# A change to a kernel

A Trainium2 kernel in raw Bass. Each change is traced through the code before it is run; then its result is given, and at the end why.

## The inputs

From the reference program:

~~~python
D_MODEL = 1024
BATCH = 1
SEQ = 512
DEPTH = 2
CHUNK = 64
Q_BLOCK = 128
HEAD_DIM = 64
N_HEADS_DIFF = 4
DIFF_V_DIM = 2 * HEAD_DIM
N_HEADS_SB = 8
N_HEADS_FOX = 8
W_DIFF = N_HEADS_DIFF * DIFF_V_DIM
W_SB = N_HEADS_SB * HEAD_DIM
W_FOX = N_HEADS_FOX * HEAD_DIM
D_MIX = W_DIFF + W_SB + W_FOX
ROT_DIM = HEAD_DIM // 4
ROPE_THETA = 500000.0
NORM_EPS = 1e-6
IN_SPLITS = [W_DIFF, W_DIFF, W_DIFF, W_DIFF,
             W_SB, W_SB, W_SB, W_SB,
             W_FOX, W_FOX, W_FOX, W_FOX,
             N_HEADS_FOX]
D_IN = sum(IN_SPLITS)
GRID_W = 64
CTX_LEN = 256
N_MIXERS = 4
EPS = 1e-6
NEG_INF = -1e30
F32 = jnp.float32
HY_ORDER = 2
HY_SHORT = 3
HY_EMB = 33
HY_FFN = 64
HY_FAST_DECAY = 0.3
HY_SLOW_DECAY = 1.5
HY_TARGET = 1e-2
HY_SHIFT = 0.05
SW_HQ = 16
SW_HKV = 4
SW_REP = SW_HQ // SW_HKV
SW_HD = 64
SW_WINDOW = 128
SW_BLOCK = SW_WINDOW
ROPE_BASE = 10000.0
GD_H = 8
GD_DK = 128
GD_DV = 128
GD_QK = GD_H * GD_DK
GD_V = GD_H * GD_DV
GD_CONV = 3
GD_CHUNK = 64
def setup_inputs(seed=0):
    out = dict(first_inputs(seed))
    for name, value in second_inputs(seed + 1).items():
        if name != "x":
            out[name + "_2"] = value
    return out
def setup_inputs(seed=0):
    import zlib
    import numpy as np
    out = dict(_drawn_inputs(seed))
    spreads = {}
    factors = {'diff_subln': 3.566,
     'ctx_2': 4.753,
     'ada_b_2': 3.944,
     'norm1_w_2': 8.0,
     'norm2_w_2': 39.707,
     'final_norm_w_2': 8.675,
     'hy_b_in_2': 7.938,
     'hy_short_b_2': 7.566,
     'hy_ffn_b1_2': 5.915,
     'hy_ffn_b2_2': 4.331,
     'hy_sin_freq_2': 8.0,
     'hy_b_out_2': 64.0,
     'sw_sink_2': 8.0}
    for name, (base, spread) in spreads.items():
        noise = np.random.default_rng([zlib.crc32(name.encode()), seed]).standard_normal(out[name].shape)
        drawn = base * np.exp(spread * noise) if base else spread * noise
        out[name] = jnp.asarray(drawn.astype(out[name].dtype))
    for name, factor in factors.items():
        out[name] = (out[name] * factor).astype(out[name].dtype)
    return out
~~~

## The kernel

This version passes the check below. Parts that the changes do not touch are left out, as marked.

~~~python
from contextlib import ExitStack
import math
import numpy as np
import concourse.bass as bass
from concourse import mybir
F32 = mybir.dt.float32
BF16 = mybir.dt.bfloat16
U32 = mybir.dt.uint32
ALU = mybir.AluOpType
ACT = mybir.ActivationFunctionType
AX_X = mybir.AxisListType.X
P = 128
# ... lines 13 to 16 left out
DEPTH = 2
# ... lines 18 to 20 left out
N_EXP = 16
# ... lines 22 to 31 left out
    at = 0
# ... lines 33 to 90 left out
    def __init__(self, at=0):
        self.at = at
# ... lines 93 to 108 left out
        self.last = None
# ... lines 110 to 113 left out
        self.last = (self.sems[sem], self.counts[sem])
# ... lines 115 to 123 left out
    A.counts = {}
    A.last = None
# ... lines 126 to 141 left out
def build(nc, a, out):
    with ExitStack() as ctx:
# ... lines 144 to 163 left out
        ID_, ON_, GV_, LV_, LS_, MOD_ = (total.take(P), total.take(P), total.take(N_GV), total.take(N_LV),
                                         total.take(DEPTH * N_LV), total.take(2 * 96))
# ... lines 166 to 201 left out
        def mod(layer, which, k, side):
            at = MOD_ + layer * 96 + (which * KD + k) * 2 + side
# ... lines 204 to 211 left out
        class Stream:
            def __init__(self, e):
                self.e, self.n = e, 0
            def load(self, src):
# ... lines 216 to 218 left out
                if self.n in (DEPTH * N_HYB + 4, DEPTH * N_HYB + 5):
                    self.e.wait_ge(S["mod_used"], DEPTH * MOD_SLOTS)
# ... lines 221 to 241 left out
        MOD_SLOTS = 24
        MOD_FIRST = 20
        H_PHASES = 3
        HY_SLOTS = [12 + 4 * (T // P // 2), 12 + 4 * (TC // P // 2) + 2 * 4]
        PHASES_TO_SWA = 1 + DEPTH * H_PHASES + 4 + 2
        SLOT_OPEN = {s: PHASES_TO_SWA + (1 if s == WSLOTS else 2 if s < WSLOTS + 7 else 3) for s in range(WSLOTS, WSLOTS + XSLOTS)}
        BEFORE_FIRST = DEPTH * N_HYB + sum(HY_SLOTS)
        FIRST_RING = [(BEFORE_FIRST + i) % WSLOTS for i in range(WSLOTS)] + list(range(WSLOTS + 2, WSLOTS + 7)) + [LATE, WSLOTS + 1]
        FIRST_OPEN = PHASES_TO_SWA - 2
        PLACE = [n % 4 for n in range(DEPTH * N_HYB)] + [n % WSLOTS for n in range(DEPTH * N_HYB, BEFORE_FIRST)]
# ... lines 252 to 257 left out
        for s_ in range(WSLOTS, WSLOTS + XSLOTS + 1):
            first_open = FIRST_OPEN + (1 if s_ in (LATE, WSLOTS + 1) else 0)
            for begin, phase_ in ((BEFORE_FIRST, first_open), (BEFORE_LAST, SLOT_OPEN.get(s_))):
                here = [n for n in range(begin, begin + 12 * N_EXP) if PLACE[n] == s_]
                if here:
                    OPENED[here[0]] = phase_
        LANDED, FREED, seen = [], [], {}
        for n, s_ in enumerate(PLACE):
# ... lines 266 to 270 left out
        def sp_load_x(e):
            for i, sem in enumerate(X_IN):
                e.dma_start(XT[:, 2 * i:2 * i + 2, :], a["x"][:, 2 * i:2 * i + 2, :]).then_inc(S[sem], 16)
        def act_setup(A):
            e = A.e
            loads = [(v(ID_, P), a["k_ident"]), (v(GV_, N_GV), a["k_gvec"]), (v(LS_, DEPTH * N_LV), a["k_lvec"])]
# ... lines 277 to 280 left out
            for i, sem in enumerate(X_IN):
# ... lines 282 to 285 left out
        def dve_setup(A):
# ... lines 287 to 290 left out
            for i, sem in enumerate(X_IN):
# ... lines 292 to 308 left out
        def act_norm(A, src, sq, rs, n, bank, turn, loads=(), summed=False):
# ... lines 310 to 323 left out
        def pe_sums(bank, x, start, stop, at=0):
# ... lines 325 to 330 left out
        def pe_spread(A, rs, n, banks, at=0):
            rows = P // (n // P)
            for g, bank in enumerate(banks):
# ... lines 334 to 336 left out
        def spread(banks, at=0):
# ... lines 338 to 340 left out
        def pe_norm(A, sq, rs, n, bank, turn, banks=None):
# ... lines 342 to 377 left out
        SEVEN = [4 * c + t for c in (1, 3, 4, 5, 7, 8, 9, 11) for t in (0, 2)]
        SEVEN_V = [4 * c for c in (2, 6, 10)]
        BLOCKS = sorted(SEVEN + SEVEN_V)
        HWHO = ["seven" if j // 2 * 2 in SEVEN or j // 4 * 4 in SEVEN_V else "dve" if (w == "v" or t % 2) else "act" for j, (_, w, t) in enumerate(HK)]
# ... lines 382 to 393 left out
        for l in range(DEPTH):
            units = []
            for j in range(len(HK)):
                units += products_of(j) if j in BLOCKS else [(j, 0, 0)] if HWHO[l][j] != "seven" else []
            bank_of = {unit: n % 7 for n, unit in enumerate(units[2 * l:])}
# ... lines 399 to 401 left out
            SAME_BANK.append({unit: [x for x in units[:n] if bank_of[x] == bank_of[unit]][-1:] for n, unit in enumerate(units)})
        ALL_PRODUCTS = [unit for j in BLOCKS for unit in products_of(j)]
        PRODUCT_NO = {unit: n + 1 for n, unit in enumerate(ALL_PRODUCTS)}
        COPIED_NO = {unit: n + 1 for n, unit in enumerate(x for x in ALL_PRODUCTS if x[1] == 0)}
        READ_NO = {unit: n + 1 for n, unit in enumerate(x for x in ALL_PRODUCTS if x[1])}
# ... lines 407 to 410 left out
        def bank_taken(l, unit):
            for x in SAME_BANK[l][unit]:
                if x[0] not in BLOCKS:
                    return [hyb_written(l, x[0])]
                return [(S["product_read"], READ_NO[x]) if x[1] else (S["copied"], COPIED_NO[x])]
            return []
        def seven(l, unit):
            return ps[:, UNIT_BANK[l][unit], 0:256]
        def wide_quarter(s, i, j):
            return Wc[s][:, 4 * j:4 * j + 4, 256 * i:256 * i + 256]
        def quarter(s, t, i, j):
            return Wc[s][:, 4 * j:4 * j + 4, (t + i) * P:(t + i + 1) * P]
        def right(i, j):
            return HTL[:, 4 * i:4 * i + 4, 256 * j:256 * j + 256]
        def left(pair, i):
            return LEFT[(4 * pair + i) % 6]
        def pool_hyb_proj(A, l):
            gp = nc.gpsimd.tensor_tensor
            def made(out, x, y, op, sem):
                if A.last:
                    A.e.wait_ge(*A.last)
                gp(out, x, y, op).then_inc(A.mark(sem), 1)
            A.last, A.counts = None, {}
            A.e.wait_ge(S["h_ready"], KD)
            made(RIGHT[0], right(0, 1), right(0, 0), ALU.subtract, "data_folded")
            made(RIGHT[1], right(1, 1), RIGHT[0], ALU.subtract, "data_folded")
            made(RIGHT[2], right(1, 1), right(0, 1), ALU.subtract, "data_folded")
            made(RIGHT[3], right(1, 0), RIGHT[1], ALU.subtract, "data_folded")
            free = [0] * 6
            for j in BLOCKS:
                n, t = l * N_HYB + j // 4 * 2, j % 4
                for half in range(2):
                    A.e.wait_ge(S[f"w_in{PLACE[n + half]}"], LANDED[n + half])
                s = PLACE[n]
                if j in SEVEN_V:
                    x, places = [WIDE_LEFT[i] for i in (1, 2, 0, 2)], ((2, 3), (4, 5), (0, 1), (4, 5))
                    w = lambda i, k: wide_quarter(s, i, k)
                else:
                    pair = SEVEN.index(j)
                    x, places = [left(pair, i) for i in range(4)], [((4 * pair + i) % 6,) for i in range(4)]
                    w = lambda i, k: quarter(s, t, i, k)
                SUMS = ((w(1, 0), w(1, 1), ALU.add, 2), (x[0], w(0, 0), ALU.subtract, 1),
                        (w(0, 0), w(1, 0), ALU.subtract, 3), (w(0, 1), x[1], ALU.subtract, 5))
                for i, (one, two, op, product) in enumerate(SUMS):
                    until = max(free[place] for place in places[i])
                    if until:
                        A.e.wait_ge(S["product"], until)
                    made(x[i], one, two, op, "filter_folded")
                    for place in places[i]:
                        free[place] = PRODUCT_NO[j, product, 1 if j in SEVEN_V else 0]
        def pe_seven(A, l, j, s):
            first = 4 * BLOCKS.index(j)
            if j in SEVEN_V:
                SL = [WIDE_LEFT[i] for i in (1, 2, 0, 2)]
                w = lambda i, k: wide_quarter(s, i, k)
            else:
                SL = [left(SEVEN.index(j), i) for i in range(4)]
                w = lambda i, k: quarter(s, j % 4, i, k)
            PRODUCTS = ((w(0, 0), right(0, 0), 0), (SL[1], RIGHT[1], 2), (SL[0], RIGHT[0], 0), (SL[2], RIGHT[2], 3),
                        (w(0, 1), right(1, 0), 0), (SL[3], right(1, 1), 4), (w(1, 1), RIGHT[3], 0))
            for unit in products_of(j):
                _, i, u = unit
                x, y, folded = PRODUCTS[i]
                for sem, count in bank_taken(l, unit):
                    A.e.wait_ge(sem, count)
                if folded and u == 0:
                    A.e.wait_ge(S["filter_folded"], first + folded)
                if j == BLOCKS[0] and i == 1:
                    A.e.wait_ge(S["data_folded"], 4)
                for k in range(4):
                    if j in SEVEN_V:
                        m = mm(seven(l, unit), y[:, k, u * P:(u + 1) * P], x[:, k, :], start=(k == 0), stop=(k == 3))
                    else:
                        m = mm(seven(l, unit), x[:, k, :], y[:, k, :], start=(k == 0), stop=(k == 3))
                    if unit == (j, 0, 0) and j % 4 == 0 and k == 0:
                        m.then_inc(S["w_used"], 2)
                m.then_inc(A.mark("product"), 1)
        def corners(j, u):
            if j in SEVEN_V:
                tiles = hyb_dest(j + u), hyb_dest(j + 2 + u)
                return [[tile[:, 256 * i:256 * i + 256] for tile in tiles] for i in range(2)]
            return [[hyb_dest(j + i)[:, 256 * k:256 * k + 256] for k in range(2)] for i in range(2)]
        def act_seven(A, l, j):
            for unit in products_of(j):
# ... lines 495 to 500 stand in the diff
                for x in (hyb_dest(j), hyb_dest(j + 1)):
                    act(x, x, fn, scale=scale).then_inc(A.mark(), 1)
        def dve_seven(A, l, j):
            def add(out, unit, x, sem="product_read"):
                A.e.wait_ge(S["product"], PRODUCT_NO[unit])
                tt(out, seven(l, unit), x, ALU.add).then_inc(A.mark(sem), 1)
            for unit in products_of(j):
                _, i, u = unit
                C = corners(j, u)
                if i == 1:
                    A.e.wait_ge(S["copied"], COPIED_NO[j, 0, u])
                    add(C[1][0], unit, C[0][0])
                if i == 2:
                    if u == 0:
                        A.e.wait_ge(S["product_read"], READ_NO[j, 1, 1 if j in SEVEN_V else 0])
                    add(C[0][1], unit, C[1][0])
                if i == 3:
                    if u == 0:
                        A.e.wait_ge(S["product_read"], READ_NO[j, 2, 1 if j in SEVEN_V else 0])
                    add(C[1][1], unit, C[0][1], None)
                    add(C[1][0], unit, C[1][0])
                if i == 4:
                    add(C[0][0], unit, C[0][0])
                if i == 5:
                    add(C[0][1], unit, C[0][1])
                if i == 6:
                    if u == 0:
                        A.e.wait_ge(S["product_read"], READ_NO[j, 5, 1 if j in SEVEN_V else 0])
                    add(C[1][0], unit, C[1][0])
                if j in SEVEN_V:
                    if u == 1 and i in (2, 3, 4):
                        yield
                elif i == 3:
                    yield
        def hyb_dest(j):
            kind, w, t = HK[j]
            return {"q": QT, "k": KT, "g": GT, "v": VN}[w][:, kind * 4 + t, :]
        NORM_BANKS = ((3, 4, 5, 6), (1, 2, 3, 4))
        def pe_hyb_proj(A, st, l):
            if l:
                s = st.get()
                for k in range(KD):
                    m = mm(ps[:, EARLY_BANKS[1], :], Wc[s][:, k, P:2 * P], EARLY[:, k, :], start=(k == 0), stop=(k == KD - 1))
                    if k == 2:
                        A.e.wait_ge(S["inverted"], 1)
                        pe_spread(A, RS, T, NORM_BANKS[1])
                m.then_inc(A.mark("psum_full"), 1)
            else:
                A.e.wait_ge(S["inverted"], 1)
                pe_spread(A, RS, T, NORM_BANKS[0])
            for j in range(2 * l, len(HK)):
                if j % 4 == 0:
                    s = st.get()
                if HWHO[l][j] == "seven":
                    if j in BLOCKS:
                        pe_seven(A, l, j, s)
                    if j == 28:
                        pe_lambda(A)
                    if j % 4 == 3 and j < len(HK) - 1:
                        st.next()
                    continue
                for sem, count in bank_taken(l, (j, 0, 0)):
                    A.e.wait_ge(sem, count)
                if l and j == 3:
                    A.e.wait_ge(S["dve_out"], 2)
                kind, w, t = HK[j]
                bank = hyb_bank(l, j)
                for k in range(KD):
                    if j == 2 * l:
                        A.e.wait_ge(S["h_ready"], k + 1)
                    m = mm(ps[:, bank, :], Wc[s][:, k, t * P:(t + 1) * P], HTL[:, k, :], start=(k == 0), stop=(k == KD - 1))
                    if k == 0 and j % 4 == 0 and j:
                        m.then_inc(S["w_used"], 2)
                m.then_inc(A.mark("psum_full"), 1)
                if j == 3:
                    A.e.wait_ge(S["const2_in"], 16)
                    for k in range(KD):
                        r = 32 * (k % 4)
                        m = mm(ps[r:r + 8, 7, :], WFF[:, k, :], HTL[:, k, :], start=(k < 4), stop=(k >= 4))
                    m.then_inc(A.mark("f_ready"), 1)
                if j % 4 == 3 and j < len(HK) - 1:
                    st.next()
            st.done(A)
            end_phase(A)
        def pe_lambda(A):
# ... lines 586 to 592 stand in the diff
            if products[l] is None:
                A.e.wait_ge(S["m_ready"], 1)
            if b % 2 == 0 and z == 0:
                A.e.wait_ge(S[f"mod_in{slot % 2}"], 16 * (slot // 2 + 1))
            w = Wm[slot % 2][:, b % 2, :]
            again = (layer, b, z + 1) in MOD_OPS
            if again and products[l]:
                A.e.wait_ge(*products[l])
            stt(PRODUCT if again else w, w, 1.0, C_ROWS[:, z, :], ALU.mult, ALU.mult, accum_out=mod(layer, b // KD, b % KD, z))\
                .then_inc(S["mod_used"] if b % 2 and not again else A.mark(), 1)
            if again:
                products[l] = A.last
        def dve_mod_bias(A):
            A.e.wait_ge(S["mod_used"], DEPTH * MOD_SLOTS)
            for layer in range(DEPTH):
                at = LS_ + layer * N_LV + LAYER_COLS["ada_b"][0]
                for z, n in ((0, 48), (1, 48 if layer == 0 else 16)):
                    x = v(MOD_ + layer * 96, 48, 2)[:, 0:n, z]
                    tt(x, x, M[:, at:at + n], ALU.add).then_inc(A.mark(), 1)
        SQ = v(QT_, KD, 512)
        RS = v(TMP_, 512)
        def act_hyb_proj(A, l):
            e = A.e
            act_root(A, RS[:, 0:P], ps[:, 7, 0:P], D)
            wff = a["w_ff"][bass.ds(l, 1)].rearrange("o p n -> (o p) n")
            e.dma_start(v(WFF_, KD * 8), wff).then_inc(S["const2_in"], 16)
            for dst, src in ((v(CT_, 1024), a["k_rope"]), (v(TMP_ + 512, 512), a["k_masks"])):
                e.dma_start(dst, src).then_inc(S["const_in"], 16)
            e.dma_start(v(VN_ + 8 * 512, WCH), a["c_rows"]).then_inc(S["i_ready"], 16)
            for j in range(len(HK)):
                if j == 2:
                    A.e.wait_ge(S["i_ready"], 16)
                    act(v(VN_ + 8 * 512, WCH), v(VN_ + 8 * 512, WCH), ACT.Silu).then_inc(A.mark("m_ready"), 1)
                if j in BLOCKS:
                    act_seven(A, l, j)
                elif HWHO[l][j] == "act":
                    A.e.wait_ge(S["psum_full"], hyb_full(l, j))
                    fn = {"g": ACT.Silu}.get(HK[j][1], ACT.Copy)
                    act(hyb_dest(j), ps[:, hyb_bank(l, j), :], fn, scale=0.125 if HK[j][1] == "q" else 1.0)\
# ... lines 632 to 637 stand in the diff
                if j == 11:
                    FT = SMALLROW
                    A.e.wait_ge(S["b_ready"], 1)
                    act(FT[1], FT[1], ACT.Exp, scale=-1.0).then_inc(A.mark(), 1)
                    A.e.wait_ge(*A.last)
                    act(FT[1], FT[1], ACT.Ln, bias=MISC[0:8, 1:2]).then_inc(A.mark("c_ready"), 1)
            A.e.wait_ge(S["const_in"], 32)
            end_phase(A)
        def dve_forget_arguments(A):
            FT = SMALLROW
            A.e.wait_ge(S["f_ready"], 1)
            ts(FT[0], ps[0:8, 7, :], lv("f_bias", p=8), None, ALU.add).then_inc(A.mark(), 1)
            A.e.wait_ge(*A.last)
            for r in (32, 64, 96):
                tt(FT[0], ps[r:r + 8, 7, :], FT[0], ALU.add).then_inc(A.mark(), 1)
                A.e.wait_ge(*A.last)
            ts(FT[1], FT[0], -1.0, None, ALU.mult).then_inc(A.mark(), 1)
            A.e.wait_ge(*A.last)
            tt(FT[1], FT[1], FT[0], ALU.max).then_inc(A.mark("b_ready"), 1)
            ts(FT[0], FT[0], 0.0, None, ALU.min).then_inc(A.mark(), 1)
            A.e.wait_ge(*A.last)
        def dve_forget_sums(A):
            FT = SMALLROW
            A.e.wait_ge(S["c_ready"], 1)
            tt(FT[0], FT[0], FT[1], ALU.subtract).then_inc(A.mark(), 1)
            nc.vector.memset(M[:, BIAS_:BIAS_ + 256], 0.0).then_inc(A.mark(), 1)
            tt(HOT, IDENT[:, 0:8], IDENT[:, 32:40], ALU.add).then_inc(A.mark(), 1)
            A.e.wait_ge(*A.last)
            tt(HOT, HOT, IDENT[:, 64:72], ALU.add).then_inc(A.mark(), 1)
            nc.vector.tensor_tensor_scan(FT[1], one_col[0:8].to_broadcast([8, 512]), FT[0], 0.0, ALU.mult, ALU.subtract).then_inc(A.mark(), 1)
            A.e.wait_ge(*A.last)
            nc.vector.tensor_copy(HOTS, HOT.unsqueeze(2).to_broadcast([P, 8, P])).then_inc(A.mark(), 1)
            nc.vector.tensor_copy(BIAS[0:8], FT[1]).then_inc(A.mark(), 1)
            A.e.wait_ge(*A.last)
            tt(FT[0], FT[1], BIAS[0:8], ALU.subtract).then_inc(A.mark(), 1)
            A.e.wait_ge(*A.last)
            nc.vector.tensor_copy(TB, FT[0]).then_inc(A.mark(), 1)
            A.e.wait_ge(*A.last)
            tt(FT[0], FT[0], TB, ALU.subtract).then_inc(A.mark(), 1)
            nc.vector.tensor_copy(BIAS[32:40], TB).then_inc(A.mark(), 1)
            A.e.wait_ge(*A.last)
            nc.vector.tensor_copy(BIAS[64:72], FT[0]).then_inc(A.mark(), 1)
        SMALLROW = [v(TMP_, 512, p=8), v(TMP_ + 512, 512, p=8)]
        def dve_hyb_proj(A, l):
            LSV = v(LS_, DEPTH, N_LV)
            nc.vector.tensor_copy(v(LV_, N_LV), LSV[:, bass.ds(l, 1), :].rearrange("p o n -> p (o n)")).then_inc(A.mark(), 1)
            dve_invert(A, RS, 1)
            A.e.wait_ge(S["spread"], 1)
            for k in range(KD):
                stt(blocks(HTL[:, k, :]), blocks(XT[:, k, :]), lv("g_pre", k), spread(NORM_BANKS[l]), ALU.mult, ALU.mult).then_inc(A.mark("h_ready"), 1)
            A.e.wait_ge(S["const_in"], 32)
            nc.vector.tensor_copy(half_words(MASK_, 4 * P), v(TMP_ + 512, 512)).then_inc(A.mark(), 1)
            tt(SMALL[:, 0:1], lv("lam_vec", 0), lv("lam_vec", 1), ALU.mult).then_inc(A.mark(), 1)
            tt(SMALL[:, 1:2], lv("lam_vec", 2), lv("lam_vec", 3), ALU.mult).then_inc(A.mark(), 1)
            tt(SMALL[:, 8:9], lv("subln"), lv("one_minus"), ALU.mult).then_inc(A.mark(), 1)
            for j in range(len(HK)):
                if j in BLOCKS:
                    steps = dve_seven(A, l, j)
                    next(steps)
                elif HWHO[l][j] == "seven":
                    next(steps, None)
                elif HWHO[l][j] == "dve":
                    out = ps[:, hyb_bank(l, j), :]
                    if hyb_full(l, j):
                        A.e.wait_ge(S["psum_full"], hyb_full(l, j))
                    if j < 2 * l:
                        if j == 0:
                            nc.vector.tensor_copy(blocks(ROOTS), spread(NORM_BANKS[l])).then_inc(A.mark(), 1)
                            A.e.wait_ge(*A.last)
                        ins = stt(hyb_dest(j), out, 0.125, ROOTS, ALU.mult, ALU.mult)
                    elif HK[j][1] == "q":
                        ins = ts(hyb_dest(j), out, 0.125, None, ALU.mult)
                    else:
                        ins = nc.vector.tensor_copy(hyb_dest(j), out)
                    ins.then_inc(A.mark("dve_out"), 1)
                if j == 7:
                    dve_forget_arguments(A)
# ... lines 715 to 722 stand in the diff
                        dve_mod_bias(A)
                    dve_forget_sums(A)
            A.e.wait_ge(S["a_ready"], 1)
            tt(SMALL[:, 4:5], SMALL[:, 3:4], SMALL[:, 2:3], ALU.subtract).then_inc(A.mark(), 1)
            A.e.wait_ge(*A.last)
            tt(SMALL[:, 5:6], SMALL[:, 4:5], lv("lam_init"), ALU.subtract).then_inc(A.mark(), 1)
            end_phase(A)
        def rope_tile(r):
            return (QT, KT)[r // 4][:, r % 4, :]
        def half_swaps(dst, src):
            return [(dst[r:r + 32], src[r ^ 32:(r ^ 32) + 32]) for r in (0, 32, 64, 96)]
        def act_rope(A, l, r):
            if r:
                A.e.wait_ge(S["g_ready"], r)
            A.e.wait_ge(*hyb_written(l, r))
            for n, (dst, src) in enumerate(half_swaps(RT, rope_tile(r))):
                act(dst, src, ACT.Copy).then_inc(A.mark("e_ready" if n == 3 else None), 1)
        def dve_rope(A, r):
            x = rope_tile(r)
            A.e.wait_ge(S["e_ready"], r + 1)
            tt(RT, RT, ROPE[:, 1, :], ALU.mult).then_inc(A.mark(), 1)
            tt(x, x, ROPE[:, 0, :], ALU.mult).then_inc(A.mark(), 1)
            A.e.wait_ge(*A.last)
            tt(x, x, RT, ALU.add).then_inc(A.mark("g_ready"), 1)
        RT = v(GT_ + 11 * 512, 512)
        HEADS = [(kind, pair) for kind in range(3) for pair in range(4)]
        UN = [(kind, pair, i) for kind, pair in HEADS for i in range(NQ)]
        LAG = 3
        def weights_t(hh):
            if HEADS[hh][0] == 0:
                return v(HT_ + hh % 2 * 2048, 1, 2048)
            if hh % 2 == 0:
                return v(HT_, 2, 2048)
            return v(KT_, (VN_ - KT_) // 2048 + 1, 2048)[:, ::(VN_ - KT_) // 2048, :]
        def pe_attn(A):
            for s in range(len(UN) + LAG):
                if s < len(UN):
                    kind, pair, i = UN[s]
                    if s >= 2:
                        A.e.wait_ge(S["probs"], s - 1)
                    kw = (i + 1) * P
                    b0 = 2 * (s % 2)
                    tile = 4 * kind + pair
                    for c in range(2):
                        r = 64 * c
                        mm(ps[:, b0 + c, 0:kw], QT[r:r + 64, tile, i * P:kw], KT[r:r + 64, tile, 0:kw], start=True, stop=False)
                    if kind == 2:
                        for c in range(2):
                            mm(ps[:, b0 + c, 0:kw], HOTS[0:72, 2 * pair + c, :], BIAS[0:72, 0:kw], start=False, stop=False)
                    for c in range(2):
                        m = mm(ps[:, b0 + c, i * P:kw], IDB, MASK[:, kind, :], start=False, stop=True)
                    m.then_inc(A.mark("scores"), 1)
                if s >= LAG:
                    u = s - LAG
                    kind, pair, i = UN[u]
                    done = u - 1 if kind == 0 else u
                    if done > 0:
                        A.e.wait_ge(S["turned_out"], done)
                    A.e.wait_ge(S["weights"], u + 1)
                    lo = 512 - (i + 1) * P if kind == 1 else 0
                    for c in range(1 if kind == 0 else 2):
                        bank = 4 + (u % 2 if kind == 0 else c)
                        for j in range(i + 1):
                            m = tr(ps[:, bank, j * P:(j + 1) * P], P_SETS[u % 4][:, c, lo + j * P:lo + (j + 1) * P], IDENT)
                    m.then_inc(A.mark("turned"), 1)
                    if i == 0 and u > 0:
                        pe_pv(A, u // NQ - 1)
            pe_pv(A, len(HEADS) - 1)
            end_phase(A)
        def pe_pv(A, hh):
            kind, pair = HEADS[hh]
            A.e.wait_ge(S["turned_out"], NQ * (hh + 1))
            if hh >= 2:
                A.e.wait_ge(S["o_out"], hh - 1)
            wt = weights_t(hh)
            wide = P if kind == 0 else 64
            for j in range(NQ):
                for c in range(P // wide):
                    col = pair * P + c * wide
                    m = mm(ps[c * wide:(c + 1) * wide, 6 + hh % 2, j * P:T], VN[:, kind * 4 + j, col:col + wide],
# ... lines 803 to 891 left out
        def pe_hyb_out(A, st, l):
            slot = [st.get(), st.get(2)]
            early = [(n, b) for half in (4, 0) for n in range(2) for b in range(half, half + 4)]
            for n, b in early + [(2, b) for b in range(KD)]:
# ... lines 896 to 898 left out
                if (n, b) == (2, 0):
                    st.next(4)
                    slot.append(st.get())
                for k in range(4):
                    m = mm(ps[:, b, :], Wr[slot[n]][:, k, b * P:(b + 1) * P], GT[:, 4 * c + k, :],
# ... lines 904 to 925 left out
            if l + 1 < DEPTH:
                s = st.get()
            for k in range(KD):
                A.e.wait_ge(S["squares"], 4 + KD + k + 1)
                m = pe_sums(7, SQ[:, k, :], k == 0, k == KD - 1)
                if l + 1 < DEPTH:
# ... lines 932 to 948 left out
        def act_hyb_out(A, l):
            if l == DEPTH - 1:
# ... lines 951 to 962 left out
            for k in range(KD):
                A.e.wait_ge(S["b_ready"], k + 1)
                act(SQ[:, k, :], XT[:, k, :], ACT.Square).then_inc(A.mark("squares"), 1)
                if l + 1 < DEPTH:
                    gain = LS_ + (l + 1) * N_LV + LAYER_COLS["g_pre"][0] + k
                    act(EARLY[:, k, :], XT[:, k, :], ACT.Copy, scale=M[:, gain:gain + 1]).then_inc(A.mark("f_ready"), 1)
            if l == DEPTH - 1:
# ... lines 970 to 996 left out
        def act_mod_norm(A, n, sq, rs, layer, which, turn, bank=7, loads=(), summed=False):
            L, X, H = side(n)
            act_norm(A, X, sq, rs, L, bank, turn, loads, summed)
            for k in range(KD):
                A.e.wait_ge(S["scaled"], (turn - 1) * KD + k + 1)
                act(H[:, k, :], H[:, k, :], ACT.Identity, bias=mod(layer, which, k, n)).then_inc(A.mark("h_ready"), 1)
        def dve_mod_norm(A, n, sq, rs, layer, which, norm, turn, banks, summed=False):
            L, X, H = side(n)
            sc = v(MOD_ + layer * 96, 48, 2)[:, (which + 1) * KD:(which + 2) * KD, n]
# ... lines 1006 to 1008 left out
            stt(g, sc, 1.0, gv(norm, layer * KD, KD), ALU.add, ALU.mult).then_inc(A.mark(), 1)
# ... lines 1010 to 1054 left out
        def window_slot(e, y, n, j):
            at = DEPTH * N_HYB + sum(HY_SLOTS[:y.n]) + 12 + n * y.ne + j
            e.wait_ge(S[f"w_in{PLACE[at]}"], LANDED[at])
            return v(SLOT_AT[PLACE[at]], 4, 512)
        def load_filter_out(e, sem, n, at=0):
# ... lines 1060 to 1064 left out
        def pe_filter(A, y, j, m, bank, at=0):
# ... lines 1066 to 1071 left out
        def dve_filter(A, y, n, j, done, bank, biased=None):
# ... lines 1073 to 1167 left out
        def dve_hy_a(A, y):
            L = y.L
            dve_mod_norm(A, y.n, v(KS_, KD, L), v(y.Q_, L), 0, 0, "norm1", 1, y.norm_banks, summed=not y.n)
            if y.n:
                for z, out_bias in enumerate((OUT_BIAS, OUT_BIAS_C)):
# ... lines 1173 to 1383 left out
        CX_AT = DEPTH * N_HYB + HY_SLOTS[0] + 12
# ... lines 1385 to 1609 left out
        SEL_, HNC_, KEPT_, IO_ = em.take(2 * 1280), em.take(2 * 1024), em.take(1024), em.take(T)
# ... lines 1611 to 1615 left out
        assert DEPTH * N_LV >= 48
# ... lines 1617 to 1626 left out
        GROUP = 4
        AUX_ENGINE = {"x": "act", "xc": "act", "g": "act", "i": "dve", "y": "dve", "yc": "dve"}
        OUTER_BANKS = (3, 0, 1, 2)
        class Moe:
            def __init__(s, layer):
                s.layer = layer
                s.ctx = layer == 0
# ... lines 1634 to 1671 left out
            def chosen(s, n, t, lo, hi):
                if s.ctx:
                    at, first, last = SEL_ + lo // GROUP % 2 * 1280, lo % GROUP, (hi - 1) % GROUP + 1
                    if n:
                        return v(at + 1024, 2, GROUP * CAP_C)[:, t, first * CAP_C:last * CAP_C]
                    return v(at, 4, GROUP * CAP_L)[:, t, first * CAP_L:last * CAP_L]
                x = v(s.SEL_ + lo // 2 % 2 * 512, 4, 2 * CAP_L)
                return x[:, t, lo % 2 * CAP_L:(hi - 1) % 2 * CAP_L + CAP_L]
            def shift(s, k, n):
                return 0.0 if s.ctx else mod(s.layer, 3, k, n)
# ... lines 1682 to 1685 left out
            def plan(s):
                inner = (2, 3, 6) if s.ctx else (2, 3, 4, 5, 6)
                for i in range(4):
                    s.put("first", OUTER_BANKS, "xc" if s.ctx else "x", 0, i)
                if s.ctx:
                    s.put("first", OUTER_BANKS, "i", 1)
# ... lines 1692 to 1730 left out
        def dve_top(A, m_, n, row, turn, done, after_rounds=None, after_count=None):
# ... lines 1732 to 1789 left out
        def pe_gate_shift(A, m_):
            for z in m_.sides:
                for k in range(KD):
                    m = mm(ps[:, 4, 32 * z:32 * z + 32], mod(m_.layer, 3, k, z).to_broadcast([P, P]), m_.RTR[:, k, :],
# ... lines 1794 to 1815 left out
        def pe_gate_rows(A, z, groups, done):
            H = side(z)[2]
            for i, (t, half) in enumerate(groups):
# ... lines 1819 to 1840 left out
        def act_gate_rows(A, m_, z, groups, done):
            HN = m_.side(z)[3]
            A.e.wait_ge(S["e_ready"], z + 1)
            for i, (t, half) in enumerate(groups):
# ... lines 1845 to 1848 left out
        def dve_gate_gain(A, m_):
            for z in m_.sides:
                scale = v(MOD_ + 96 * m_.layer, 48, 2)[:, 4 * KD:5 * KD, z]
                stt(GAINS[z], scale, 1.0, gv("norm2", m_.layer * KD, KD), ALU.add, ALU.mult).then_inc(A.mark("k_ready"), 1)
# ... lines 1853 to 1986 left out
        def act_first_gate(A, m_):
            e = A.e
            e.dma_start(m_.RTR, a["router"][m_.layer].rearrange("p (k n) -> p k n", n=32)).then_inc(S["const_in"], 16)
# ... lines 1990 to 2170 left out
        def act_second_gate(A, m_):
            H = side(0)[2]
            e = A.e
            e.dma_start(m_.RTR, a["router"][m_.layer].rearrange("p (k n) -> p k n", n=32)).then_inc(S["const_in"], 16)
# ... lines 2175 to 2280 left out
        def dve_aux(A, m_, spot):
            for n in m_.spots.get(spot, ()):
# ... lines 2283 to 2288 left out
                if kind == "y":
                    stt(XT[:, j, :], ps[:, bank, :], mod(m_.layer, 5, j, 0), XT[:, j, :], ALU.mult, ALU.add)\
# ... lines 2291 to 2304 left out
                else:
                    for d in range(2):
                        k = 2 * j + d
                        stt(CT[:, k, :], ps[:, bank, 256 * d:256 * d + 256], mod(m_.layer, 5, k, 1), CT[:, k, :], ALU.mult, ALU.add)\
# ... lines 2309 to 2312 left out
        def pe_moe_d(A, m_, st):
            pe_aux(A, m_, "first")
# ... lines 2315 to 2354 left out
        def pe_moe_both(A, m_, st):
# ... lines 2356 to 2380 left out
            pe_aux(A, m_, "first")
# ... lines 2382 to 2442 left out
        def act_moe_d(A, m_):
# ... lines 2444 to 2459 left out
            act_aux(A, m_, "first")
# ... lines 2461 to 2478 left out
        def dve_moe_d(A, m_):
# ... lines 2480 to 2518 left out
            if m_.ctx:
                select(1)
                dve_aux(A, m_, "first")
# ... lines 2522 to 2570 left out
        def act_sw_a(A):
# ... lines 2572 to 2578 left out
            for j, (w, n, t) in enumerate(SWT):
                if j % 2 == 0:
                    A.e.wait_ge(S["psum_full"], j + 1)
                    for i, (dst, src, sc) in enumerate(sw_dests(j)):
# ... lines 2583 to 2600 left out
        def pe_sw_a(A, st):
            pe_norm(A, SQW(T), v(RT2_, T), T, 7, 1, SW_BANKS[0])
            for j, (w, n, t) in enumerate(SWT):
# ... lines 2604 to 2632 left out
        def dve_sw_a(A):
# ... lines 2634 to 2641 left out
            for j in range(len(SWT)):
                if j % 2:
                    A.e.wait_ge(S["psum_full"], j + 1)
                    for i, (dst, src, sc) in enumerate(sw_dests(j)):
# ... lines 2646 to 2652 left out
        def act_sw_rope(A, r):
# ... lines 2654 to 2657 left out
            for n, (dst, x) in enumerate(half_swaps(SW_SWAP[r % 2], SW_ROPE[r])):
# ... lines 2659 to 2688 left out
        TURN_AT = {x: n for n, x in enumerate(TURNS)}
# ... lines 2690 to 2699 left out
        def pe_sw_c(A):
            for s in range(len(SU) + SLAG):
# ... lines 2702 to 2718 left out
                if s < len(SU):
# ... lines 2720 to 2722 left out
                    masked = [(x, 3 if kb < i else 2) for x, kb in enumerate(window(i)) if kb != i]
# ... lines 2724 to 2792 left out
                        nc.vector.tensor_copy(OS[64 * rp:64 * rp + 64, 2 * g:2 * g + 2, i * P:(i + 1) * P], src[:, :, rp, :])\
                            .then_inc(A.mark("o_out" if h and rp else None), 1)
            for s in range(len(SU) + SLAG):
                if s < len(SU):
                    g, i, rp = SU[s]
                    wd = 640 if wide(s) else 512
                    at = 2 * (s % 4)
                    nm, sink = MISC[:, 32 + at:34 + at], MISC[:, 80 + 4 * g + 2 * rp:82 + 4 * g + 2 * rp]
                    A.e.wait_ge(S["scores"], s + 1)
                    both = score_cols(s, 0, 0, 1536).rearrange("p (c n) -> p c n", c=2)[:, :, 0:wd]
                    nc.vector.tensor_reduce(nm, both, AX_X, ALU.max, negate=True).then_inc(A.mark(), 1)
                    A.e.wait_ge(*A.last)
                    tt(nm, nm, sink, ALU.min).then_inc(A.mark(), 1)
                    A.e.wait_ge(*A.last)
                    tt(MISC[:, 48 + at:50 + at], nm, sink, ALU.subtract).then_inc(A.mark("maxima"), 1)
                if 1 <= s <= len(SU):
                    u = s - 1
                    wd = 640 if wide(u) else 512
                    at = 2 * (u % 4)
                    A.e.wait_ge(S["probs"], u + 1)
                    sm = MISC[:, 40 + at:42 + at]
                    tt(sm, sm, MISC[:, 48 + at:50 + at], ALU.add).then_inc(A.mark(), 1)
                    A.e.wait_ge(*A.last)
                    nc.vector.reciprocal(sm, sm).then_inc(A.mark(), 1)
                    A.e.wait_ge(*A.last)
                    for c in range(2):
                        x = PW[u % 4][:, c, 0:wd]
                        ts(x, x, sm[:, c:c + 1], None, ALU.mult).then_inc(A.mark("weights" if c else None), 1)
                u = s - SLAG
                if u >= 4 and u % 4 == 0:
                    evac_o(u // 4 - 1)
            evac_o(len(SU) // 4 - 1)
            end_phase(A)
        FINAL_SQ, FINAL_RS = v(HN1_, KD, T), v(XS1_, P)
        def pe_final(A):
            for k in range(KD):
                A.e.wait_ge(S["squares"], k + 1)
                m = pe_sums(7, FINAL_SQ[:, k, :], k == 0, k == KD - 1)
            m.then_inc(A.mark("stat"), 1)
            A.e.wait_ge(S["inverted"], 1)
            pe_spread(A, FINAL_RS, T, GATE_SPREAD, P)
        def act_final(A, m_):
            act_load_root(A)
            for k in range(KD):
                A.e.wait_ge(*m_.evacuated(m_.jobs.index(("y", N_EXP // 2 - 1, k))))
                act(FINAL_SQ[:, k, :], XT[:, k, :], ACT.Square).then_inc(A.mark("squares"), 1)
            A.e.wait_ge(S["stat"], 1)
            act_root(A, FINAL_RS, ps[:, 7, 0:P], D)
            for k in range(0, KD, 2):
                A.e.wait_ge(S["scaled"], k + 1)
                A.e.dma_start(out[:, k, :], HTL[:, k, :]).then_inc(S["stored"], 16)
            A.e.wait_ge(S["stored"], 16 * KD)
        def sp_final(e):
            for k in range(1, KD, 2):
                e.wait_ge(S["scaled"], k + 1)
                e.dma_start(out[:, k, :], HTL[:, k, :]).then_inc(S["stored"], 16)
            e.wait_ge(S["stored"], 16 * KD)
        def dve_final(A):
            dve_invert(A, FINAL_RS, 1)
            A.e.wait_ge(S["spread"], 1)
            for k in range(KD):
                stt(blocks(HTL[:, k, :]), blocks(XT[:, k, :]), gv("final", k), spread(GATE_SPREAD, P), ALU.mult, ALU.mult)\
                    .then_inc(A.mark("scaled"), 1)
            A.e.wait_ge(*A.last)
        MOES = [Moe(0), Moe(1)]
        @block.sync
        def _(sp):
            st = Stream(sp)
            sp_load_x(sp)
            def experts(layer):
                for e in range(N_EXP):
                    for c in range(12):
                        st.load(a["moe_w"][layer, e, c])
            for l in range(DEPTH):
                wi, wo = (a[n][bass.ds(l, 1)] for n in ("w_in", "w_out"))
                def project(c):
                    for half in range(2):
                        st.load(wi[:, 2 * c + half].rearrange("o p n -> (o p) n"))
                def modulate(slot):
                    if slot >= 2:
# ... lines 2873 to 2884 stand in the diff
            for y in HYENAS:
                for c in range(12):
                    st.load(a["hy_w_in_2"][c])
                for c, _o in UNITS:
                    for j in range(y.ne):
                        st.load(a[f"k_win_{y.tag}"][c * y.ne + j])
                for c in list(range(4)) * (2 * y.n):
                    st.load(a["hy_w_out_2"][c])
            experts(0)
            for c in range(6):
                st.load(a["sw_w_in_2"][c])
            for c in range(4):
                st.load(a["sw_w_out_2"][c])
            experts(1)
            S.phase = PHASES_TO_SWA + 3
            sp_final(sp)
        @block.tensor
        def _(e):
            A = Engine(e, "pe", S)
            st = Stream(e)
            pe_setup(A)
            for l in range(DEPTH):
                pe_hyb_proj(A, st, l)
                pe_attn(A)
                pe_hyb_out(A, st, l)
            pe_hy_a(A, HYENAS[0], st)
            pe_hy_b(A, HYENAS[0], st)
            pe_hy_a(A, HYENAS[1], st)
            pe_ctx_b(A, st)
            pe_first_gate(A, MOES[0], st)
            pe_moe_both(A, MOES[0], st)
            pe_sw_a(A, st)
            pe_sw_c(A)
            pe_second_gate(A, MOES[1], st)
            pe_moe_d(A, MOES[1], st)
            pe_final(A)
        @block.scalar
        def _(e):
            A = Engine(e, "act", S)
            act_setup(A)
            for l in range(DEPTH):
                act_hyb_proj(A, l)
                act_attn(A)
                act_hyb_out(A, l)
            act_hy_a(A, HYENAS[0])
            act_hy_b(A, HYENAS[0])
            act_hy_a(A, HYENAS[1])
            act_ctx_b(A)
            act_first_gate(A, MOES[0])
            act_moe_d(A, MOES[0])
            act_sw_a(A)
            act_sw_c(A)
            act_second_gate(A, MOES[1])
            act_moe_d(A, MOES[1])
            act_final(A, MOES[1])
        @block.vector
        def _(e):
            A = Engine(e, "dve", S)
            dve_setup(A)
            for l in range(DEPTH):
                dve_hyb_proj(A, l)
                dve_attn(A)
                dve_hyb_out(A)
            dve_hy_a(A, HYENAS[0])
            dve_hy_b(A, HYENAS[0])
            dve_hy_a(A, HYENAS[1])
            dve_ctx_b(A)
            dve_first_gate(A, MOES[0])
            dve_moe_d(A, MOES[0])
            dve_sw_a(A)
            dve_sw_c(A)
            dve_second_gate(A, MOES[1])
            dve_moe_d(A, MOES[1])
            dve_final(A)
        @block.gpsimd
        def _(e):
            A = Engine(e, "pool", S)
            for p in range(PHASES_TO_SWA + 3):
                if p in (1, 1 + H_PHASES):
                    pool_hyb_proj(A, p // H_PHASES)
# ... lines 2965 to 2971 left out
def pack_vectors(inp):
# ... lines 2973 to 2980 left out
    for l in range(DEPTH):
# ... lines 2982 to 3017 left out
def expert_slots(gate, up, down, halves_first):
# ... lines 3019 to 3022 left out
    for at, (x, y, cx, cy) in enumerate(pairs):
# ... lines 3024 to 3029 left out
def prepare(inputs):
# ... lines 3031 to 3034 left out
    arrays["w_in"] = np.stack([column_slots(rotated_apart(w_in[l][:, :6144])) for l in range(DEPTH)])
    arrays["w_ff"] = np.ascontiguousarray(w_in[:, :, 6144:].reshape(DEPTH, KD, P, 8).transpose(0, 2, 1, 3).reshape(DEPTH, P, KD * 8))
    arrays["w_out"] = np.stack([row_slots(np.roll(w, -512, axis=0)) for w in f("w_out")])
    arrays["ada_w_2"] = np.ascontiguousarray(
        f("ada_w_2").transpose(0, 2, 1).reshape(DEPTH, 24, 2, P, D).transpose(0, 1, 3, 2, 4).reshape(DEPTH, 24, P, WCH))
# ... lines 3040 to 3042 left out
    arrays["moe_w"] = np.stack([expert_slots(f("moe_w_gate_2")[l], f("moe_w_up_2")[l], f("moe_w_down_2")[l], l == 0)
                                for l in range(DEPTH)])
# ... lines 3045 to 3050 left out
    for n, x in shape_constants().items():
        arrays["k_" + n] = np.ascontiguousarray(x)
    return arrays
def kernel(**inputs):
# ... lines 3055 to 3058 left out
    aps = {n: nc.dram_tensor("in_" + n, x.shape, F32, kind="ExternalInput").ap() for n, x in arrays.items()}
    out = nc.dram_tensor("out_x", (P, KD, T), F32, kind="ExternalOutput").ap()
    build(nc, aps, out)
    r = run_bass_kernel_spmd(nc, [{"in_" + n: x for n, x in arrays.items()}], core_ids=[0])
    o = np.asarray(r.results[0]["out_x"])
    return np.ascontiguousarray(o.transpose(2, 1, 0).reshape(1, T, D))
~~~

## The check

Each version is built for the chip and then run in the instruction-level simulator with its race detector on. The run must end, and the outputs must be finite and agree with the reference within bounds. A version can fail by a data race, a semaphore race, a deadlock, NaN or inf, wrong values, a read of memory that it has not written, or a refusal by the build. The simulator fills memory that was never written with NaN and refuses most reads of bytes that still belong to an earlier tile.

## Change 1, to the kernel above

~~~diff
--- before.py
+++ after.py
@@ -495,6 +495,7 @@
                 if unit[1] == 0:
                     A.e.wait_ge(S["product"], PRODUCT_NO[unit])
                     act(corners(j, unit[2])[0][0], seven(l, unit), ACT.Copy).then_inc(A.mark("copied"), 1)
+        def act_seven_last(A, l, j):
             if HK[j][1] in "gq":
                 fn, scale = {"g": (ACT.Silu, 1.0), "q": (ACT.Copy, 0.125)}[HK[j][1]]
                 A.e.wait_ge(*hyb_written(l, j))
@@ -586,7 +587,14 @@
             A.e.wait_ge(S["b_ready"], 1)
             mm(ps[:, 7, 0:2], ONES, SMALL[:, 0:2], start=True, stop=True).then_inc(A.mark("d_ready"), 1)
         MOD_OPS = [(layer, b, z) for layer in range(DEPTH) for b in range(48) for z in range(2) if z == 0 or layer == 0 or b < 16]
-        MOD_SPLIT = [MOD_FIRST, DEPTH * MOD_SLOTS - MOD_FIRST]
+        MOD_TILE, MOD_ISSUE = {}, {}
+        for l in range(DEPTH):
+            here = [x for x in MOD_OPS if l == (x[0] * MOD_SLOTS + x[1] // 2 >= MOD_FIRST)]
+            MOD_TILE.update({x: (l, 2 + n * 33 // len(here)) for n, x in enumerate(here)})
+        for slot in range(DEPTH * MOD_SLOTS):
+            first = slot < 2 or MOD_FIRST <= slot < MOD_FIRST + 2
+            before = [t for (layer, b, z), (l, t) in MOD_TILE.items() if layer * MOD_SLOTS + b // 2 == slot - 2]
+            MOD_ISSUE[slot] = (int(slot >= MOD_FIRST), 1 if first else max(before) // 4 + 1)
         products = [None] * DEPTH
         def dve_mod_product(A, l, layer, b, z):
             slot = layer * MOD_SLOTS + b // 2
@@ -632,6 +640,8 @@
                         .then_inc(A.mark("act_out"), 1)
                 if j >= 12 and j % 2 == 0 and (j - 12) // 2 < 8:
                     act_rope(A, l, (j - 12) // 2)
+                if j in BLOCKS:
+                    act_seven_last(A, l, j)
                 if j == 35:
                     A.e.wait_ge(S["d_ready"], 1)
                     act(SMALL[:, 2:4], ps[:, 7, 0:2], ACT.Exp).then_inc(A.mark("a_ready"), 1)
@@ -715,8 +725,7 @@
                 if j >= 13 and (j - 13) % 2 == 0 and (j - 13) // 2 < 8:
                     dve_rope(A, (j - 13) // 2)
                 for layer, b, z in MOD_OPS:
-                    at = layer * MOD_SLOTS + b // 2 - l * MOD_FIRST
-                    if 0 <= at < MOD_SPLIT[l] and j == 2 + (2 * at + b % 2) * 33 // (2 * MOD_SPLIT[l]):
+                    if MOD_TILE[layer, b, z] == (l, j):
                         dve_mod_product(A, l, layer, b, z)
                 if j == 35:
                     if l == DEPTH - 1:
@@ -2873,12 +2882,11 @@
                         sp.wait_ge(S["mod_used"], slot - 1)
                     sp.dma_start(v(SLOT_AT[4 + slot % 2], WCH), a["ada_w_2"][slot // MOD_SLOTS, slot % MOD_SLOTS])\
                         .then_inc(S[f"mod_in{slot % 2}"], 16)
-                first, last = ((0, MOD_FIRST), (MOD_FIRST, DEPTH * MOD_SLOTS))[l]
                 project(0)
                 for c in range(1, 12):
                     project(c)
-                    if c <= 8:
-                        for slot in range(first + (last - first) * (c - 1) // 8, first + (last - first) * c // 8):
+                    for slot in range(DEPTH * MOD_SLOTS):
+                        if MOD_ISSUE[slot] == (l, c):
                             modulate(slot)
                 for c in range(6):
                     st.load(wo[:, c].rearrange("o p n -> (o p) n"))
~~~

### Trace

1. The diff, hunk by hunk.
   - Hunk 1 splits `act_seven`. The PSUM copies into `corners(...)` stay, and the in-place `act(x, x, fn, scale=scale)` moves into `act_seven_last`.
   - Hunk 2 replaces `MOD_SPLIT` by two tables. `MOD_TILE` maps an op to (layer pass, DVE tile). `MOD_ISSUE` maps a slot to (pass, SP chunk).
   - Hunk 3 calls `act_seven_last` after `act_rope` at the same j.
   - Hunk 4 selects the DVE products by `MOD_TILE`.
   - Hunk 5 makes SP call `modulate(slot)` where `MOD_ISSUE[slot] == (l, c)`, and removes `first, last`.
   - Buffers touched include places 4 and 5 of the slots, C_ROWS, PRODUCT and the q/g tiles. Semaphores touched include `mod_in0/1`, `mod_used`, `e_ready`, `g_ready` and ACT's own.

2. Are the tables complete? Layer 0 has 48*2 = 96 ops. Layer 1 has 32 with b<16 and 32 above, which is 64. The condition `slot >= MOD_FIRST` with 20 puts b<40 of layer 0 (80 ops) in pass 0. The other 16 + 64 = 80 go to pass 1. Tiles are `2 + n*33//80`: n=0 gives 2, n=40 gives 18, n=79 gives 34. Each op has exactly one tile from 2 to 34, so all precede `dve_mod_bias` at j == 35. The comprehensions run at once inside `build`, so their `l` is the right one. In `before` the inner `l` is local to the list.

3. Does each slot get a chunk within `range(1, 12)`? Slots 0, 1, 20 and 21 take c=1.
   - Slot 2: slot 0 ends at n=3, tile 3, so c=1.
   - Slot 3: slot 1 ends at n=7, tile 4, c=2.
   - Slot 4: slot 2 ends at n=11, tile 6, c=2.
   - Slot 5: slot 3 ends at n=15, tile 8, c=3.
   - Slot 19: slot 17 ends at n=71, tile 31, c=8.
   - Pass 1, slots 20 to 31 have four ops each and 32 to 47 have two. Slot 47: slot 45 ends at n=48+28-1=75, tile 32, c=9.

   The chunks do not decrease, and 9 is at most 11. All 48 slots are loaded once, in ascending order. `max(before)` is never taken on an empty list.

4. Can SP block in `modulate` and starve the tile it waits for? `sp.wait_ge(S["mod_used"], slot - 1)` needs slots 0 to slot-2 done, the last on tile t, with c = t//4+1. Chunks 0 to c are already requested by then, covering tiles up to 4c+3, above t. For slot 2, SP waits after `project(1)` for tile 3, whose weights are chunk 0. For slot 47, SP waits after `project(9)` for tile 32 of chunk 8. The wait asks for nothing behind it on SP's queue.

5. The reverse direction: can DVE wait for a slot that SP holds behind a `project(c)` which needs PE to go further? Hybrid places are n % 4, two per chunk, so chunk c reuses chunk c-2. `w_used` rises by 2 at the first matmul of a chunk (`unit == (j, 0, 0) and j % 4 == 0`). `project(c)` therefore needs PE to have started chunk c-1 = t//4. The exact FREED lines are left out; this is the reading that the increments give.
   - Slot 5: first op n=20, tile 10; `project(3)` needs PE to start tile 8, whose banks are released by readers of earlier tiles. DVE stands at tile 10, past them.
   - Slot 47 (pass 1): first op n=78, tile 34; `project(9)` needs PE to start tile 32.
   - Generally the first op of slot s comes at least three ops after the start of t's op, so t is at or below the tile DVE holds. A product is issued after that tile's own `next(steps)`, so PE's predecessors are served.

   No cycle appears.

6. Is `w` overwritten while in use, or `mod_in` shared? A slot's last op is b odd and not `again`, and carries the `mod_used` increment. There is one per slot, so slot s overwrites place 4 + s%2 only after slot s-2 is read. DVE is a strict FIFO by the Trainium skill's PSUM page. Both DMAs of one parity are never in flight together, so the DMA page's warning about two in-flight DMAs on one semaphore is met. The DVE wait `16 * (slot // 2 + 1)` equals the full count. Slot 20 waits for 19, so slot 18 is finished.

7. z=0 and z=1 of one b can now fall on different tiles: n=2 gives tile 2 and n=3 tile 3. The z=0 op reads w and writes PRODUCT; the z=1 op overwrites w later on the same queue. The next `again` op waits `products[l]` before it writes PRODUCT. `products[l] is None` still meets the first op of each pass and waits `m_ready`, raised at ACT's j == 2 before that iteration waits for `psum_full`. For layer 1 with b >= 16 no op is `again`, and w is written in place. The `mod_in` wait sits on b even, z=0, the first op of each slot in list order.

8. C_ROWS lies in VN tiles 8 to 11, first overwritten by ACT's copy for block 40. The last product reads it at tile 34. Product (40, 0, 0) waits through `bank_taken` for a unit seven back among seven banks, from blocks 36 or 38, and those reads follow tile 34 on DVE. The last product tile was also 34 before: 2 + 39*33//40. Closed.

9. ACT's new order at j=12: copies for block 12, `act_rope(0)`, then the scaling. DVE at j=12 waits `copied`, which ACT raises first. DVE at 13 finishes block 12 by `next(steps, None)`, then `dve_rope(0)` waits `e_ready` 1. ACT's scaling waits `hyb_written(l, 12)`, which those steps serve. At j=26, rope 7 waits `g_ready` 7, produced by DVE at j=25. That needs copies of block 24, issued by ACT at j=24. ACT at 24 runs its copies and rope 6 and has no scaling, block 24 being a v block. Each wait points to an earlier iteration, and the move removes a wait in front of rope.

10. Do the moved operands collide? Rope touches tiles 0 to 7 and RT in GT tile 11. RT is finished by j=27, and that GT tile belongs to g of the last chunk, j=47. Scaling touches blocks 12 and up during rope, which are different tiles. Blocks 4 and 6 are k tiles and 8 is v, so they scale nothing. The wait before scaling moved with it, and it still precedes `end_phase`. Marks are counted when issued, so the changed order renumbers ACT's own semaphore consistently. Left-out lines that hold literal counts cannot be seen. `MOD_SPLIT` has no printed use left.

11. Weighing. The riskiest new access is SP's just-in-time DMA into places 4 and 5. The line that closes it is `sp.wait_ge(S["mod_used"], slot - 1)`, with c = t//4+1 keeping SP from starving tile t. The reordered ACT scaling is closed by `A.e.wait_ge(*hyb_written(l, j))`. No fault was found, so the forecast is a pass, with what risk remains in the unseen FREED and `hyb_written` lines.

Verdict before the run: it passes the check (chance of passing: 87 in 100).

### Result

The version passed the check. It also gave the right result on a Trainium2 chip.

## Why change 1 passed

A near version deadlocked:

~~~text
DeadlockException: Deadlock detected!
simulate(): machine quiescent with 6 timeline(s) still parked — deadlock:
  Core 0: ACT waits for PE, PE waits for SP, SP waits for DVE, DVE waits for ACT.
  Core 0: ACT is stuck at I-12668 (Activation, kernel.py:497): product_a (Sem188) is 56 and must be >= 57. PE I-3401 (Matmult, kernel.py:484) would add 1, but comes 5 instructions after I-3396, where PE is stuck; 97 more instructions would add to it.
[cut]
~~~

From that version to this one:

~~~diff
--- before.py
+++ after.py
@@ -588,4 +588,12 @@
             mm(ps[:, 7, 0:2], ONES, SMALL[:, 0:2], start=True, stop=True).then_inc(A.mark("d_ready"), 1)
         MOD_OPS = [(layer, b, z) for layer in range(DEPTH) for b in range(48) for z in range(2) if z == 0 or layer == 0 or b < 16]
+        MOD_TILE, MOD_ISSUE = {}, {}
+        for l in range(DEPTH):
+            here = [x for x in MOD_OPS if l == (x[0] * MOD_SLOTS + x[1] // 2 >= MOD_FIRST)]
+            MOD_TILE.update({x: (l, 2 + n * 33 // len(here)) for n, x in enumerate(here)})
+        for slot in range(DEPTH * MOD_SLOTS):
+            first = slot < 2 or MOD_FIRST <= slot < MOD_FIRST + 2
+            before = [t for (layer, b, z), (l, t) in MOD_TILE.items() if layer * MOD_SLOTS + b // 2 == slot - 2]
+            MOD_ISSUE[slot] = (int(slot >= MOD_FIRST), 1 if first else max(before) // 4 + 1)
         products = [None] * DEPTH
         def dve_mod_product(A, l, layer, b, z):
@@ -717,7 +725,6 @@
                 if j >= 13 and (j - 13) % 2 == 0 and (j - 13) // 2 < 8:
                     dve_rope(A, (j - 13) // 2)
-                here = [x for x in MOD_OPS if l == (x[0] * MOD_SLOTS + x[1] // 2 >= MOD_FIRST)]
-                for n, (layer, b, z) in enumerate(here):
-                    if j == 2 + n * 33 // len(here):
+                for layer, b, z in MOD_OPS:
+                    if MOD_TILE[layer, b, z] == (l, j):
                         dve_mod_product(A, l, layer, b, z)
                 if j == 35:
@@ -2876,10 +2883,9 @@
                     sp.dma_start(v(SLOT_AT[4 + slot % 2], WCH), a["ada_w_2"][slot // MOD_SLOTS, slot % MOD_SLOTS])\
                         .then_inc(S[f"mod_in{slot % 2}"], 16)
-                first, last = ((0, MOD_FIRST), (MOD_FIRST, DEPTH * MOD_SLOTS))[l]
                 project(0)
                 for c in range(1, 12):
                     project(c)
-                    if c <= 8:
-                        for slot in range(first + (last - first) * (c - 1) // 8, first + (last - first) * c // 8):
+                    for slot in range(DEPTH * MOD_SLOTS):
+                        if MOD_ISSUE[slot] == (l, c):
                             modulate(slot)
                 for c in range(6):
~~~

SP could most easily have broken this. `modulate(slot)` makes SP wait for `mod_used` at `slot - 1`, and every later `project` queues behind that wait. It is safe only if the weights of tile t, where DVE finishes slot-2, were requested first. `MOD_ISSUE` sets c to `max(before) // 4 + 1`, one chunk past t's own, so `project(t//4)` is already issued.

The near version has the same product tiles but issues slots evenly: in pass 1, c=4 gives slots 30 to 33. Slot 33 needs slot 31 finished. Its last op is n=47, tile 2 + 47*33//80 = 21, in chunk 5. SP stands before `project(5)`, so the wait needs weights behind itself.

The message fits. Blocks 4, 6, 12, 14, 16 and 18 give 7 products each and wide block 8 gives 14, which is 56. The missing 57th is the first of block 20, also chunk 5. ACT waits for that product, PE likely for chunk 5's weights, SP for DVE's `mod_used`, DVE for ACT. In the passing version slot 33 moves to c = 21//4 + 1 = 6.

The deciding rule comes from the code: a wait on an in-order issue queue must not need a load queued behind it. The message shows the cycle.

The trace in hindsight. The forecast was right. Steps 3 and 4 decided it: the chunk counts recompute, and "The wait asks for nothing behind it on SP's queue" is exactly what the near version lacks. Slot 33, the tight case, was covered only by the general rule.

Step 8 is false in "those reads follow tile 34 on DVE": seven units before (40, 0, 0) is (38, 0, 0), read by ACT's copy. The order holds because PE first passes the later units of block 38, whose banks wait for DVE's reads of block 36.

Step 9 is false in "Each wait points to an earlier iteration": ACT's scaling of block j waits for DVE's last steps of that block, which run at DVE's j+1, as at j=12 and 13. No cycle follows, because those steps come before `dve_rope` in that iteration and need only block j's products and copies.

Steps 8 and 10 guess at the unprinted `HK` for VN and GT tiles; step 5 rests on the unprinted FREED lines. The pass settles the doubts about `hyb_written` and FREED for the simulator's schedule.

To carry over. When consumers of a double-buffered stream are rescheduled but its loads share one issue queue with other weights, compute for each load the tile that frees its buffer, and check that this tile's own weights are issued before the wait.
